# A change to a kernel

A Trainium2 kernel in raw Bass. Each change is traced through the code before it is run; then its result is given, and at the end why.

## The inputs

From the reference program:

~~~python
D_MODEL = 1024
BATCH = 1
SEQ = 1024
DEPTH = 2
CHUNK = 64
Q_BLOCK = 128
RMS_EPS = 1e-6
N_BUCKETS = 32
MAX_DISTANCE = 128
A_HEADS = 4
A_HEAD_DIM = 64
A_V_DIM = 2 * A_HEAD_DIM
A_WIDTH = A_HEADS * A_V_DIM
B_HEADS = 8
B_HEAD_DIM = 64
B_WIDTH = B_HEADS * B_HEAD_DIM
IDX_HEADS = 8
IDX_DIM = 64
TOPK_MAX = 256
BIAS_HEADS = A_HEADS + B_HEADS
L0_WIDTH = A_WIDTH + B_WIDTH
L0_SIZES = (A_HEADS * 2 * A_HEAD_DIM, A_HEADS * 2 * A_HEAD_DIM, A_WIDTH,
            B_WIDTH, B_HEAD_DIM, B_HEAD_DIM,
            IDX_HEADS * IDX_DIM, IDX_DIM, IDX_HEADS,
            L0_WIDTH)
L0_COLS = sum(L0_SIZES)
C_HEADS = 16
C_NOPE = 64
C_ROPE = 32
C_V = 64
Q_LORA = 384
KV_LORA = 256
C_WIDTH = C_HEADS * C_V
ROPE_THETA = 10000.0
L1_SIZES = (Q_LORA, KV_LORA, C_ROPE, C_WIDTH)
L1_COLS = sum(L1_SIZES)
N_EVEN = (DEPTH + 1) // 2
N_ODD = DEPTH // 2
DEPTH_2 = 1
HEAD_DIM = 64
MIX_WIDTH = D_MODEL
ATTN_WIDTH = MIX_WIDTH // 2
FOURIER_WIDTH = MIX_WIDTH - ATTN_WIDTH
Q_PER_KV = 4
def setup_inputs(seed=0):
    out = dict(first_inputs(seed))
    for name, value in second_inputs(seed + 1).items():
        if name != "x":
            out[name + "_2"] = value
    return out
def setup_inputs(seed=0):
    import zlib
    import numpy as np
    out = dict(_drawn_inputs(seed))
    spreads = {}
    factors = {'e_norm': 3.543,
     'e_lam_k1': 5.14,
     'e_lam_q2': 5.408,
     'e_subln': 7.591,
     'o_norm': 8.0,
     'o_q_norm': 8.0,
     'o_kv_norm': 8.0,
     'final_norm': 2.769,
     'rel_bias_2': 4.604,
     'b_ada_2': 3.554,
     'norm_mix_g_2': 8.0,
     'norm_ffn_g_2': 8.0,
     'b_fourier_2': 8.0,
     'q_norm_g_2': 8.0,
     'k_norm_g_2': 8.0,
     'sink_2': 8.0}
    for name, (base, spread) in spreads.items():
        noise = np.random.default_rng([zlib.crc32(name.encode()), seed]).standard_normal(out[name].shape)
        drawn = base * np.exp(spread * noise) if base else spread * noise
        out[name] = __import__('jax').numpy.asarray(drawn.astype(out[name].dtype))
    for name, factor in factors.items():
        out[name] = (out[name] * factor).astype(out[name].dtype)
    return out
~~~

## The kernel

This version passes the check below. Parts that the changes do not touch are left out, as marked.

~~~python
import math
from contextlib import ExitStack
import numpy as np
import concourse.bass as bass
from concourse import mybir
F32 = mybir.dt.float32
# ... lines 7 to 12 stand in the diff
P = 128
SEQ = 1024
D = 1024
NB = SEQ // P
KD = D // P
EPS = 1e-6
NEG = -1.0e30
TAKEN = -3.0e38
CHUNK = 64
TOPK = 256
# ... lines 23 to 31 left out
class Core:
    def __init__(self, nc, ctx):
        self.nc, self.ctx = nc, ctx
        self.scope = ctx
        self.taken = []
    def sb(self, name, shape, dtype=F32):
        return self.scope.enter_context(self.nc.sbuf_tensor(name, shape, dtype))
    def sem(self, name):
        self.taken.append(self.nc.alloc_semaphore(name=name))
        return self.taken[-1]
# ... lines 42 to 49 left out
    def dram(self, name, shape):
        return self.nc.dram_tensor(name, shape, F32).ap()
class Chain:
    def __init__(self, core, name):
        self.sem, self.n, self.eng = core.sem(name), 0, None
# ... lines 55 to 63 stand in the diff
    def __init__(self, k, a, t, onehot, band, lamv, lamp):
        self.nc, self.a, self.t, self.onehot, self.band, self.lamv, self.lamp = k.nc, a, t, onehot, band, lamv, lamp
        self.tab1 = k.sb("tab1", [32, 12])
        self.tab2 = k.sb("tab2", [32, 8])
        self.far = k.sb("tab_far", [12, 1])
        self.lamd = k.sb("lamd", [P, 4])
        self.in_, self.lam_in, self.pe_ = k.sem("tb_in"), k.sem("tb_lam_in"), k.sem("tb_pe")
        self.dot, self.ex, self.ready = k.sem("tb_dot"), k.sem("tb_exp"), k.sem("tb_rows")
        self.link = Chain(k, "tb_chain")
    def load(self, e):
        a, in_ = self.a, self.in_
        e.dma_start(self.t.ident[:], a["c_ident"]).then_inc(in_, 16)
        e.dma_start(self.onehot, a["c_onehot"]).then_inc(in_, 16)
        e.dma_start(self.tab1[:], a["rel_bias"]).then_inc(in_, 16)
        e.dma_start(self.tab2[:], a["rel_bias_2"]).then_inc(in_, 16)
        e.dma_start(self.band, a["c_band"]).then_inc(in_, 16)
    def load_lambda(self, e):
        for i, n in enumerate(("e_lam_q1", "e_lam_k1", "e_lam_q2", "e_lam_k2")):
# ... lines 82 to 87 left out
    def dve_rows(self, e):
        nc, link, ps, rows_ = self.nc, self.link, self.t.ps, self.t.bias_rows
        link.eng = e
# ... lines 91 to 94 left out
    def dve_dots(self, e):
        nc, link = self.nc, self.link
        e.wait_ge(self.lam_in, 64)
        for i in range(2):
            ins = nc.vector.tensor_tensor_reduce(out=self.lamp, in0=self.lamv[:, 2 * i, :], in1=self.lamv[:, 2 * i + 1, :],
                                                 scale=1.0, scalar=0.0, op0=ALU.mult, op1=ALU.add,
                                                 accum_out=self.lamd[:, i:i + 1])
# ... lines 102 to 106 left out
        nc, link, neg = self.nc, self.link, self.t.neglam
# ... lines 108 to 110 left out
class Norm:
    BUFS = 3
    def __init__(self, k, tag, t, src, gain, hT, ndim=D, keep=None, banks=range(4), xbuf=None, junk=None):
# ... lines 114 to 122 left out
        self.junk = k.sb(f"{tag}_junk", [P, ndim])[:] if junk is None else junk
# ... lines 124 to 132 left out
        self.link = Chain(k, f"{tag}_chain")
# ... lines 134 to 137 left out
    def load(self, e, b):
        last = b - self.BUFS
        if last >= 0:
            e.wait_ge(self.turned, (last + 1) * self.NG)
        e.dma_start(self.X(b), self.src[b * P:(b + 1) * P, :]).then_inc(self.x_in[b % self.BUFS], 16)
    def act(self, e, b):
# ... lines 144 to 151 left out
        self.nc.scalar.activation(self.junk, self.X(b), ACT.Square, accum_out=self.stat[:, 0, col]).then_inc(self.squares, 1)
# ... lines 153 to 155 left out
    def dve(self, e):
        for _ in self.dve_steps(e):
            pass
    def dve_steps(self, e):
        nc, link, stat = self.nc, self.link, self.stat
        link.eng = e
# ... lines 162 to 171 left out
    def move(self, e, b):
        for i, (c, n) in enumerate(self.parts):
# ... lines 174 to 178 left out
    def pe(self, e, b):
        e.wait_ge(self.scaled, b + 1)
        for i, (c, n) in enumerate(self.parts):
# ... lines 182 to 188 left out
class SummedNorm:
    BANKS, NG = 4, 2
    def __init__(self, k, tag, t, src, gain, split, whole, xbuf, last, early, mod=None, twice=False):
        self.early = early
        self.nc, self.t, self.src, self.gain, self.split, self.whole = k.nc, t, src, gain, split, whole
        self.xbuf, self.last, self.mod, self.twice = xbuf, last, mod, twice
        self.x_in = k.sems(f"{tag}_xin", len(xbuf))
        self.gcol = k.sb(f"{tag}_g", [P, KD])
        self.eps = k.sb(f"{tag}_eps", [P, 1])
        self.warm = k.sb(f"{tag}_warm", [P, 1])
        self.stat = k.sb(f"{tag}_stat", [P, 3, NB])
        self.g_in, self.eps_set, self.sums = k.sem(f"{tag}_gin"), k.sem(f"{tag}_eps"), k.sem(f"{tag}_sums")
        self.root, self.scaled = k.sem(f"{tag}_root"), k.sem(f"{tag}_scaled")
        self.turned, self.moved = k.sem(f"{tag}_turned"), k.sem(f"{tag}_moved")
        self.highs, self.done = k.sem(f"{tag}_highs"), k.sem(f"{tag}_lows")
        self.link = Chain(k, f"{tag}_chain")
# ... lines 205 to 208 left out
    def load(self, e, b):
        n = len(self.xbuf)
        if b == 0:
            return
        if b >= n:
            e.wait_ge(self.turned, (b - n + 1) * self.NG)
        e.dma_start(self.X(b), self.src[b * P:(b + 1) * P, :]).then_inc(self.x_in[b % n], 16)
# ... lines 216 to 222 left out
    def dve_roots(self, e):
        V, link, t, stat = self.nc.vector, self.link, self.t, self.stat
        link.eng = e
# ... lines 226 to 244 left out
    def dve_scale_first(self, e):
        e.wait_ge(self.early, 16)
# ... lines 247 to 283 left out
class RowSums:
    def __init__(self, k, tag, t, junk, x=None, gain=None, gain_in=None):
        self.nc, self.t, self.junk, self.x, self.gain, self.gain_in = k.nc, t, junk, x, gain, gain_in
        self.squared, self.weighted = k.sem(f"{tag}_rows_squared"), k.sem(f"{tag}_rows_weighted")
    def square(self, out, rows, i, col):
        return self.nc.scalar.activation(out, rows, ACT.Square, accum_out=self.t.sums[:, i, col:col + 1])
    def act(self, e, at, m, i):
        y, col = at.y[m % 2][:], at.order[m]
        if self.gain is None:
            e.wait_ge(at.y_done, m + 1)
            self.square(self.junk[0], y, 0, col).then_inc(self.squared, 1)
# ... lines 295 to 300 left out
    def act_half(self, e, at, i):
# ... lines 302 to 306 left out
        self.square(self.junk[0][:, c], at.y[m % 2][:, c], 0, col)
        if self.gain is not None:
            e.wait_ge(self.weighted, m + i + 1)
            self.square(self.junk[1][:, c], self.x(m)[:, c], 1, col)
    def dve(self, e, at, m):
        if self.gain is not None:
            e.wait_ge(self.gain_in, 16)
            e.wait_ge(at.y_done, m + 1)
            self.nc.vector.tensor_tensor(self.x(m), at.y[m % 2][:], self.gain, ALU.mult).then_inc(self.weighted, 1)
# ... lines 316 to 320 left out
class Strip:
    def __init__(self, kind, n, loads, put, slot=None, tile=None, of=None):
        self.kind, self.n, self.loads, self.put, self.slot, self.tile, self.of = kind, n, loads, put, slot, tile, of
        self.wide = -(-n // P)
        self.groups = {"T": 2 * self.wide, "K": NB, "X": 2}[kind]
# ... lines 326 to 329 left out
class Projection:
    def __init__(self, k, tag, t, hT, kc, strips, wbuf, banks, norm=None, sequence=None):
# ... lines 332 to 336 left out
        self.sequence = sequence or [(i, j) for i, s in enumerate(strips) for j in range(s.groups)]
        self.turn = {item: g for g, item in enumerate(self.sequence)}
        self.slot = [i % 2 if s.slot is None else s.slot for i, s in enumerate(strips)]
        self.end = [1 + max(self.turn[i, j] for j in range(s.groups)) for i, s in enumerate(strips)]
# ... lines 341 to 346 left out
    def load(self, e, i):
        if self.free[i]:
            e.wait_ge(self.made, self.free[i])
        slot = self.slot[i]
        for c, ap in self.strips[i].loads:
            e.dma_start(self.w[slot][:, :, c:c + ap.shape[1]], rows(ap)).then_inc(self.w_in[slot], 16)
    def sp(self, e, after=(), before=None):
# ... lines 354 to 381 left out
    def pe_group(self, e, i, j):
# ... lines 383 to 385 left out
        if s.kind == "X":
            e.wait_ge(self.put, max(self.turn[s.of, j], g - len(self.banks)) + 1)
# ... lines 388 to 423 left out
class SplitProjection(Projection):
    def __init__(self, k, tag, t, strips, wide, raw, banks, norm, high_at, sequence=None):
        high = [k.sb(f"{tag}_wh{i}", [P, KD, n], F32R) for i, n in enumerate(wide)]
        Projection.__init__(self, k, tag, t, None, KD, strips, high, banks, norm, sequence)
        self.raw, self.high_at = raw, high_at
        self.low = [k.sb(f"{tag}_wl{i}", [P, KD, n], F32R) for i, n in enumerate(wide)]
        self.raw_in, self.highs, self.lows = k.sems(f"{tag}_raw_in", 2), k.sem(f"{tag}_w_highs"), k.sem(f"{tag}_w_lows")
    def load(self, e, i):
        for half in range(2):
            self.load_half(e, i, half)
# ... lines 434 to 537 left out
class GateTurnedSpill:
    def __init__(self, k, tag, gateT_d, tile=None):
        self.nc = k.nc
        self.tile = tile or [k.sb(f"{tag}_g{i}", [P, 512])[:] for i in range(2)]
        self.ready = k.sem(f"{tag}_gready")
        self.stored = k.lasting_sems(f"{tag}_gst", 2)
        self.gateT_d = gateT_d
# ... lines 545 to 562 left out
class Map:
    def __init__(self, lhsT, rhs, width, adds, sink=None, stage=None):
        self.lhsT, self.rhs, self.width, self.adds, self.sink, self.stage = lhsT, rhs, width, adds, sink, stage
class Pair:
    def __init__(self, block, maps, values, chunk=None, joined=False, out=None, after=None):
        self.block, self.maps, self.values, self.chunk, self.joined = block, maps, values, chunk, joined
        self.out, self.after = out, after
        self.width = maps[0].width
        self.nk = self.width // P
        self.groups = [(c, min(4, self.nk - c)) for c in range(0, self.nk, 4)]
        self.sides = (0,) if joined else (0, 1)
class Turn:
    def __init__(self, n, engine, moved, slot, used):
        self.n, self.bank, self.engine, self.moved, self.slot, self.used = n, 4 + n % 2, engine, moved, slot, used
class PairAttention:
    def __init__(self, k, tag, t, pairs, scale, tiled, lhs_out, w_out, w_in, gate_in, add_end, q_ready=None, mover=None,
# ... lines 579 to 585 left out
        sb, sem = k.sb, k.sem
        width = max(u.width for u in pairs)
# ... lines 588 to 595 left out
        self.over = tiles.get("over") or [sb(f"{tag}_over{i}", [P, P]) for i in range(2)]
# ... lines 597 to 606 left out
        self.link = Chain(k, f"{tag}_dve_chain")
# ... lines 608 to 651 left out
        n, at = divmod(u, self.per)
# ... lines 653 to 799 left out
    def act_exp(self, e, u, side):
# ... lines 801 to 807 left out
        nc.scalar.activation(self.p[2 * (u % 2) + side][:, 0:pair.width], self.S(u, side)[:, 0:pair.width], ACT.Exp,
                             bias=self.stat[:, 1, s], scale=self.scale,
                             accum_out=self.stat[:, 2, s]).then_inc(self.exped, 1)
# ... lines 811 to 850 left out
        nc, link, st, pair = self.k.nc, self.link, self.stat, self.pairs[u]
# ... lines 852 to 854 left out
        S, top, far = self.S(u, side), st[:, 0, s], None
# ... lines 856 to 880 left out
    def dve_norm(self, e, u, side):
        nc, link, st, pair = self.k.nc, self.link, self.stat, self.pairs[u]
        v = 2 * u + side
        s, p = slice(v % 8, v % 8 + 1), self.p[2 * (u % 2) + side][:, 0:pair.width]
        if pair.joined:
            if side == 0:
                return
            s0, p0 = slice((v - 1) % 8, (v - 1) % 8 + 1), self.p[2 * (u % 2)][:, 0:pair.width]
# ... lines 889 to 901 left out
        nc.vector.tensor_copy(self.over[u % 2][:].rearrange("p (i n) -> p i n", i=2),
# ... lines 903 to 927 left out
    def dve(self, e):
        self.link.eng = e
# ... lines 930 to 982 left out
class OutSplit:
    FIRST = KD // 2
    def __init__(self, k, t, first, fixed, still):
# ... lines 986 to 999 left out
    def load(self, e, w):
        for i in range(2):
            e.dma_start(self.raw[:, 2 * i:2 * i + 2, :], rows(w)[:, self.FIRST + 2 * i:self.FIRST + 2 * i + 2, :]).then_inc(self.raw_in[i], 16)
    def pe(self, e, n, h, c):
# ... lines 1004 to 1012 left out
        for part, (x, w) in enumerate(((xh, wh), (xh, wl), (xl, wh))):
# ... lines 1014 to 1036 left out
    def dve(self, e, at, u):
        if u < KD // 2:
            e.wait_ge(self.highs, u + 1)
            self.nc.vector.tensor_tensor(self.low[:, u, :], self.raw[:, u, :], self.high[:, u, :].bitcast(F32), ALU.subtract).then_inc(self.lows, 1)
        elif u % at.per == 0:
            self.dve_mix(e, at, u // at.per - 1)
        if u % at.per == at.per - 1:
            n = u // at.per
            e.wait_ge(self.fixed_highs, n + 1)
            self.nc.vector.tensor_tensor(self.fixed_l[:], self.fixed(at.order[n]), self.fixed_h[:].bitcast(F32), ALU.subtract).then_inc(self.fixed_lows, 1)
class RowLogits:
    TURN, COL, CONST = 2, 384, 256
    def __init__(self, k, a, t, gain, y):
# ... lines 1050 to 1060 left out
        self.junk, self.warm = k.sb("r_junk", [P, D]), k.sb("r_warm", [P, 1])
        self.g_in, self.ready, self.routed, self.squared = (k.sem(f"r_{n}") for n in ("g_in", "ready", "routed", "squared"))
        self.turned, self.act_moved, self.dve_moved = k.sem("r_turned"), k.sem("r_act_moved"), k.sem("r_dve_moved")
        self.link = Chain(k, "r_gain_chain")
# ... lines 1065 to 1067 left out
    def load(self, e):
        e.dma_start(self.wr[:], rows(self.a["w_router_2"][0])).then_inc(self.g_in, 16)
        e.dma_start(self.gain[:], self.a["norm_ffn_g_2_col"]).then_inc(self.g_in, 16)
    def dve_start(self, e):
        V, t = self.nc.vector, self.t
        self.link.eng = e
# ... lines 1074 to 1086 left out
    def turn(self, bank, y, i):
# ... lines 1088 to 1097 left out
    def pe(self, e, at, u):
        b = u // at.per - 2
        if b >= 0 and u % at.per == self.TURN:
            e.wait_ge(at.y_done, b + 1)
            for i in range(2):
# ... lines 1103 to 1105 left out
                self.turn(x.bank, self.y[b], i).then_inc(at.turned, 1)
# ... lines 1107 to 1125 left out
    def pe_end(self, e, at):
# ... lines 1127 to 1130 left out
        for i in range(2):
            self.turn(i, self.y[NB - 2], i).then_inc(self.turned, 1)
        at.pe_pieces(e, last[KD:KD + 4])
        e.wait_ge(*at.ended(0))
        self.turn(2, self.y[NB - 1], 0).then_inc(self.turned, 1)
# ... lines 1136 to 1142 left out
        self.turn(3, self.y[NB - 1], 1).then_inc(self.turned, 1)
# ... lines 1144 to 1147 left out
    def square(self, e, b, part=slice(0, D), col=None):
        e.wait_ge(self.squared, b)
        col = self.place(b) if col is None else col
        return self.nc.scalar.activation(self.junk[:, part], self.y[b][:, part], ACT.Square, accum_out=self.t.sums[:, 1, col:col + 1])
# ... lines 1152 to 1180 left out
        e.wait_ge(self.turned, 4)
        self.nc.vector.tensor_copy(*self.moved(NB - 1, 3, 1)).then_inc(self.dve_moved, 1)
def offset_bias(tensor_ap, heads, first, n):
    return bass.AP(tensor_ap.tensor, heads[0] * P * REL_LEN + REL_ZERO - first,
# ... lines 1185 to 1190 stand in the diff
    SEL_AT[_b] = _at
    _at += (_b + 1) * P
SEL_LEN = _at
EARLY0, EARLY1 = 1664, 776
def layer0(k, a, t):
    with ExitStack() as persist:
        k.scope = persist
        t.bias_rows = k.sb("bias_rows", [P, REL_LEN])
        with ExitStack() as first:
            k.scope = first
            early = IndexRoom(k)
# ... lines 1202 to 1209 left out
        sel = k.sb("sel", [P, SEL_LEN])
        with ExitStack() as proj:
            k.scope = proj
            gate = layer0_project(k, a, t, early, qaT, kaT, va, qbT, kb, vw, sel, bias)
        return layer0_attend(k, a, t, qaT, kaT, va, qbT, kb, vw, sel, bias, gate)
class IndexRoom:
    def __init__(self, k):
        self.qiT = k.sb("qiT", [P, 4, SEQ])
        self.ki = k.sb("ki", [P, 1, SEQ])
        self.turned = k.sb("l0_turned", [P, SEQ])
        self.relu = [k.sb(f"l0_relu{i}", [P, SEQ]) for i in range(2)]
        self.slot = [k.sb(f"l0_w2{part}", [P, KD, 256], F32R) for part in "hl"]
        self.key_high = k.sb("l0_wkh", [P, KD, 72], F32R)
        self.eps, self.warm = k.sb("n0_eps", [P, 1]), k.sb("n0_warm", [P, 1])
        self.stat = k.sb("n0_stat", [P, 3, NB])
        k.sb("l0_kb_rest", [P, SEQ - KD * 72 - 40])
        self.x = [k.sb(f"l0_x{i}", [P, D]) for i in range(2)]
# ... lines 1227 to 1232 stand in the diff
        self.nc, self.t, self.src, self.gain, self.x = k.nc, t, src, gain, room.x
        self.gains, self.junk = room.relu[0][:], room.turned[:]
        self.split = [k.sb(f"l0_hT{part}", [P, KD, SEQ], F32R) for part in "hl"]
        self.eps, self.warm, self.stat = room.eps, room.warm, room.stat
        self.x_in = k.sems("n0_xin", len(self.x))
        self.g_in, self.eps_set, self.squares, self.root = k.sem("n0_gin"), k.sem("n0_eps"), k.sem("n0_sq"), k.sem("n0_root")
        self.scaled, self.turned = k.sem("n0_scaled"), k.sem("n0_turned")
        self.highs, self.done = k.sem("n0_highs"), k.sem("n0_lows")
        self.link = Chain(k, "n0_chain")
# ... lines 1242 to 1245 left out
    def load(self, e, b):
        n = len(self.x)
        if b >= n:
            e.wait_ge(self.turned, (b - n + 1) * self.NG)
        e.dma_start(self.X(b), self.src[b * P:(b + 1) * P, :]).then_inc(self.x_in[b % n], 16)
    def act_square(self, e, b):
# ... lines 1252 to 1258 left out
        self.nc.scalar.activation(self.junk, self.X(b), ACT.Square, accum_out=self.stat[:, 0, col]).then_inc(self.squares, 1)
# ... lines 1260 to 1293 left out
class SplitStrips:
    BANKS = range(4, 8)
    def __init__(self, k, t, norm, strips, slots, raw, own, sequence):
        self.k, self.t, self.norm, self.strips, self.slots, self.raw = k, t, norm, strips, slots, raw
        self.turn = {item: g for g, item in enumerate(sequence)}
        weighted = [i for i, s in enumerate(strips) if s.kind != "X"]
        self.place = {i: n for n, i in enumerate(weighted)}
        self.room = {i: n for n, i in enumerate(i for i in weighted if i not in own)}
        self.own = own
        self.earlier = {i: max((x for x in self.room if x < i), default=None) for i in self.room}
        end = [1 + max(self.turn[i, j] for j in range(s.groups)) for i, s in enumerate(strips)]
        self.free = {i: max((end[x] for x in weighted if x < i and strips[x].slot == strips[i].slot), default=0) for i in weighted}
        self.raw_in, self.own_in = k.sems("l0_raw_in", 2), k.sem("l0_own_in")
        self.made, self.put, self.highs, self.lows = (k.sem(f"l0_{n}") for n in ("made", "put", "w_highs", "w_lows"))
    def load_own(self, e, i):
        e.dma_start(self.own[i], rows(self.strips[i].loads[0][1])).then_inc(self.own_in, 16)
    def load(self, e, i):
        s, of = self.strips[i], rows(self.strips[i].loads[0][1])
        for half in range(2):
            if self.earlier[i] is not None:
                e.wait_ge(self.lows, 2 * self.place[self.earlier[i]] + half + 1)
            e.dma_start(self.raw[half][:, :, 0:s.n], of[:, half * KD // 2:(half + 1) * KD // 2, :]).then_inc(self.raw_in[half], 16)
# ... lines 1316 to 1319 left out
    def act_high(self, e, i):
# ... lines 1321 to 1323 left out
        for half in range(2):
# ... lines 1325 to 1327 left out
            else:
                e.wait_ge(self.raw_in[half], 16 * (self.room[i] + 1))
# ... lines 1330 to 1336 left out
    def pe_group(self, e, i, j):
        nc, s, g = self.k.nc, self.strips[i], self.turn[i, j]
        bank = self.BANKS[g % 4]
        if s.kind == "X":
            e.wait_ge(self.put, max(self.turn[s.of, j], g - 4) + 1)
# ... lines 1342 to 1350 left out
        for c in range(KD):
# ... lines 1352 to 1362 left out
            for n, (lhs, rhs) in enumerate(products):
                last = nc.tensor.matmul(out, lhs, rhs, start=c + n == 0, stop=c == KD - 1 and n == 2)
        last.then_inc(self.made, 1)
    def act_group(self, e, i, j):
        s, g = self.strips[i], self.turn[i, j]
        e.wait_ge(self.made, g + 1)
        s.put(e, s.at(j), self.t.ps[:, self.BANKS[g % 4], 0:{"T": 512, "K": s.n, "X": 4 * s.n}[s.kind]]).then_inc(self.put, 1)
class GateStrips:
    def __init__(self, k, tile, gateT_d):
        self.nc, self.tile, self.gateT_d = k.nc, tile, gateT_d
        self.ready, self.stored = k.sem("l0_gready"), k.lasting_sems("l0_gst", 2)
# ... lines 1374 to 1393 left out
def layer0_project(k, a, t, early, qaT, kaT, va, qbT, kb, vw, sel, bias):
    nc = k.nc
    qiT, ki, relu = early.qiT, early.ki, early.relu
    W = a["e_w_in"][0]
    col = lambda c, n: [(0, W[:, c:c + n])]
    tables = Tables(k, a, t, sel[0:32, 0:REL_LEN], sel[0:8, REL_LEN:2 * REL_LEN], sel[:, 1024:1280].rearrange("p (i n) -> p i n", n=A_DIM), sel[:, 1280:1344])
    norm = SplitNorm(k, t, a["x"][0], a["e_norm"], early)
    slots = [[k.sb(f"l0_w{i}{part}", [P, KD, 256], F32R) for part in "hl"] for i in range(2)]
# ... lines 1402 to 1413 stand in the diff
        e.dma_start(t.rel_rows_d[0:12], t.bias_rows[0:12, :]).then_inc(rows_sent, 16)
        e.dma_start(t.rel_rows_d[12:20], t.bias_rows[32:40, :]).then_inc(rows_sent, 16)
    def spread_rows(e, n):
        table, h = divmod(4 * n, 12)
# ... lines 1418 to 1422 left out
    VA0, KI, QI0, QI1, VA1, KB, QA0, QA1, G0, G1, KA0, KA1, QB0, QB1, G2, G3, WI, VB = range(18)
    strips = [
# ... lines 1425 to 1429 left out
        Strip("T", P, col(2048, P), put_twice(nc, kb, 64, early.turned), 2),
# ... lines 1431 to 1441 left out
        Strip("X", 64, [], put_turned(nc, vw, 0, 64), 2, early.turned, KB),
# ... lines 1443 to 1448 left out
    sequence = [*high(VA0), *high(KI), *norms(0, 1), *group(VA0, 0), *norms(2), *high(QI0), *group(VA0, 1), *norms(3),
# ... lines 1450 to 1458 left out
                *all_of(KA0), *high(QB0), *all_of(KA1), *high(QB1), *all_of(QB0), *high(G2), *all_of(QB1), *high(G3),
                *all_of(G2), *all_of(G3)]
    pr = SplitStrips(k, t, norm, strips, slots, raw, {KI: early.key_raw}, [x for what, x in sequence if what == "group"])
    def dve_add(e, n):
        score, part = sel[:, SEL_AT[SMALL]:SEL_AT[SMALL] + (SMALL + 1) * P], relu[n % 2][:, 0:(SMALL + 1) * P]
        e.wait_ge(cut, n + 1)
        if n == 0:
            e.wait_ge(pr.put, pr.turn[WI, 0] + 1)
            link(nc.vector.tensor_scalar(minus[:], vw[:, SMALL, 64:72], -1.0, None, ALU.mult))
            nc.vector.tensor_scalar(score, part, minus[:, 0:1], None, ALU.mult).then_inc(used, 1)
        else:
            e.wait_ge(used, n)
            nc.vector.scalar_tensor_tensor(score, part, minus[:, n:n + 1], score, ALU.mult, ALU.add).then_inc(used, 1)
    def act_weigh(e, n):
# ... lines 1473 to 1475 left out
        if h == 0:
            e.wait_ge(pr.put, pr.turn[WI, b // 4] + 1)
        nc.scalar.activation(part, part, ACT.Copy, scale=vw[:, b, 64 + h:65 + h]).then_inc(weighed, 1)
    def pool_add(e, n):
        b, h = work[n]
        score, part = sel[:, SEL_AT[b]:SEL_AT[b] + (b + 1) * P], relu[n % 2][:, 0:(b + 1) * P]
        e.wait_ge(weighed, n - 7)
        e.wait_ge(used, n)
        if h == 0:
            nc.gpsimd.tensor_copy(score, part).then_inc(used, 1)
        else:
            nc.gpsimd.tensor_tensor(score, score, part, ALU.add).then_inc(used, 1)
    with ExitStack() as s:
        block = s.enter_context(nc.Block())
        @block.sync
        def _(e):
# ... lines 1492 to 1509 left out
            for n, i in enumerate((QA1, G0, G1, KA0)):
                spread_rows(e, n)
                pr.load(e, i)
            spread_rows(e, 4)
            gate.store(e, 0)
            pr.load(e, KA1)
# ... lines 1516 to 1527 stand in the diff
        def _(e):
            for what, n in sequence:
                if what == "high":
                    pr.pool_low(e, n)
# ... lines 1532 to 1537 left out
            nc.gpsimd.memset(bias[0:CHUNK, :, P + CHUNK:2 * P], NEG)
            e.wait_ge(rel_out[1], 32)
        @block.tensor
        def _(e):
            tables.pe(e)
            for what, n in sequence:
                if what == "norm":
                    norm.pe(e, n)
                elif what == "group":
                    if pr.turn[n] < 2:
                        e.wait_ge(tables.ready, 2)
                    pr.pe_group(e, *n)
                elif what == "logits" and n % 2 == 0:
# ... lines 1551 to 1555 left out
                    if b in (SMALL, NB // 2):
                        e.wait_ge(pr.put, pr.turn[QI0 if h < 4 else QI1, 2 * (b // 4) + h // 2 % 2] + 1)
                    width = (b + 1) * P
                    for c in range(0, width, 512):
                        c1 = min(c + 512, width)
                        for d in range(2):
# ... lines 1562 to 1564 left out
                            if c1 == width:
                                last.then_inc(logits, 1)
        @block.scalar
        def _(e):
# ... lines 1569 to 1571 left out
            for what, n in sequence:
# ... lines 1573 to 1584 left out
                else:
# ... lines 1586 to 1588 left out
                    width = (work[n][0] + 1) * P
                    nc.scalar.activation(relu[n % 2][:, 0:width],
                                         t.ps[:, 2 * (n % 2):2 * (n % 2) + 2, :].rearrange("p b n -> p (b n)")[:, 0:width],
                                         ACT.Relu).then_inc(cut, 1)
                    if n >= 8:
                        act_weigh(e, n)
        @block.vector
# ... lines 1596 to 1607 stand in the diff
                    link(nc.vector.match_replace(line, best[:], line, TAKEN))
                link(nc.vector.tensor_scalar(score, score, TAKEN / 2, NEG, ALU.is_lt if few else ALU.is_gt, ALU.mult))
            nc.vector.memset(norm.eps[:], EPS).then_inc(norm.eps_set, 1)
            norm.dve_scale(e, 0)
# ... lines 1612 to 1616 left out
                    norm.dve_scale(e, b + 2)
            tables.dve_dots(e)
            for n in range(8):
                dve_add(e, n)
# ... lines 1621 to 1627 stand in the diff
    with ExitStack() as scope:
        k.scope = scope
        wo = k.sb("l0_wo", [P, KD, D])
        xb = [k.sb(f"l0_xb{i}", [P, D]) for i in range(2)]
# ... lines 1632 to 1640 left out
        early = k.lasting_sems("l0_early", 1)[0]
        def near(h, b):
            return (0, bias[:, h, P:2 * P]) if b == 0 else ((b - 1) * P, bias[:, h, :])
        def squares(e, n, h):
# ... lines 1645 to 1649 left out
            link(V.tensor_tensor_reduce(out=sq[:], in0=part, in1=part, scale=1.0, scalar=0.0,
                                        op0=ALU.mult, op1=ALU.add, accum_out=ms[:, 0, h:h + 1]))
            if h == A_HEADS - 1:
                link(V.tensor_scalar(x, ms[:, 0, :], 1.0 / A_V, EPS, ALU.mult, ALU.add))
                link(V.tensor_scalar(z.bitcast(I32), x.bitcast(I32), 1, None, ALU.logical_shift_right))
                V.tensor_scalar(y.bitcast(I32), z.bitcast(I32), -1.0, float(0x5F3759DF), ALU.mult, ALU.add).then_inc(squared, 1)
# ... lines 1656 to 1658 left out
            def link(ins):
                nonlocal ops
                ops += 1
                ins.then_inc(done, 1)
                e.wait_ge(done, ops)
# ... lines 1664 to 1672 left out
        for n, b in enumerate(order):
# ... lines 1674 to 1680 left out
            for c in range(B_HEADS // 2):
                maps = []
                for i, r in enumerate(halves):
                    adds = [near(A_HEADS + 2 * c + i, b)]
                    if b in SEL_AT:
                        adds.append((0, sel[:, SEL_AT[b]:SEL_AT[b] + w]))
# ... lines 1687 to 1691 left out
        at = PairAttention(k, "a0", t, pairs, A_DIM ** -0.5, True, lambda n, b, c: at.mixT[n % 2][:, c, :], wo,
                           (w_in, 16), g_in, add_end, gate=gT, heads=A_HEADS, gain=subln, gained=gained,
                           sums=RowSums(k, "l0", t, [k.sb("l0_junk", [P, D])[:]]))
# ... lines 1695 to 1698 left out
        def _(e):
# ... lines 1700 to 1704 left out
            for n, b in enumerate(order):
# ... lines 1706 to 1714 left out
            e.dma_start(early_rows, t.x1_d[order[0] * P:(order[0] + 1) * P, :]).then_inc(early, 16)
# ... lines 1716 to 1735 left out
        at.early, at.early_rows = early, early_rows
        return at
def layer1(k, a, t, before):
    nc = k.nc
    KQ, KK = Q_LORA // P, KV_LORA // P
    with ExitStack() as persist:
# ... lines 1742 to 1746 left out
        early = Ahead(k, a, raw)
        with ExitStack() as proj:
            k.scope = proj
            gate = layer1_project(k, a, t, proj, lat, qlT, klT, raw, early, before)
        k.scope = persist
        return layer1_attend(k, a, t, lat, qlT, klT, raw, gate, early)
class Ahead:
    def __init__(self, k, a, raw):
        self.nc, self.a = k.nc, a
        self.cos, self.sin = (k.sb(f"h_{n}", [P, NB, C_ROPE // 2]) for n in ("cos", "sin"))
        self.c = k.sb("ada_c", [P, KD])
        flat = [x[:].rearrange("p c n -> p (c n)") for x in raw]
        self.wqr = flat[0][:, 0:3 * 512].rearrange("p (c n) -> p c n", n=512)
        self.wv = flat[1].rearrange("p (c n) -> p c n", n=C_HEADS * C_V)
        self.rope_in, self.wqr_in, self.wv_in = k.sem("h_rope_in"), k.sem("h_wqr_in"), k.sem("h_wv_in")
        self.c_in, self.silu = k.sem("ada_c_in"), k.sem("ada_silu")
# ... lines 1763 to 1777 left out
def layer1_project(k, a, t, scope, lat, qlT, klT, raw, early, before):
# ... lines 1779 to 1785 left out
    norm = SummedNorm(k, "n1", t, t.x1_d, a["o_norm_col"], hT, whole, [before.early_rows, *xbuf], before.order[NB - 1], before.early)
    flat = [x.rearrange("p c n -> p (c n)") for x in norm.whole]
    gate = GateTurnedSpill(k, "l1", t.gateT_d, [flat[0][:, 0:512], flat[0][:, 512:1024]])
    nq = Norm(k, "nq", t, None, a["o_q_norm_col"], qlT, Q_LORA, lat[:, :, 0:Q_LORA], junk=flat[1][:, 0:Q_LORA])
    nkv = Norm(k, "nkv", t, None, a["o_kv_norm_col"], klT, KV_LORA, lat[:, :, Q_LORA:Q_LORA + KV_LORA], junk=flat[1][:, 512:512 + KV_LORA])
    NK, NV, G0, G1 = range(4)
    pr = SplitProjection(k, "l1", t, [
        Strip("K", nl // 2, [(0, W[:, 0:nl // 2])], put_K(nc, lat, 0, nl // 2)),
        Strip("K", nl // 2, [(0, W[:, nl // 2:nl])], put_K(nc, lat, nl // 2, nl)),
        Strip("T", 512, [(0, W[:, nl:nl + 512])], gate.put(0)),
        Strip("T", 512, [(0, W[:, nl + 512:nl + 1024])], gate.put(1)),
    ], (512, 512), raw, range(4, 8), norm, {(4,): 1, (1, 3): G0, (G0, 1): G1})
    k.sb("n1_x0", [P, D])
    with ExitStack() as s:
        block = s.enter_context(nc.Block())
        @block.sync
        def _(e):
# ... lines 1803 to 1805 left out
            early.load_tables(e)
            gate.store(e, 0)
            e.wait_ge(pr.lows, 2 * G1 + 1)
            early.load_rope_weights(e)
            e.wait_ge(pr.lows, 2 * G1 + 2)
            early.load_value_weights(e)
# ... lines 1812 to 1835 left out
        def _(e):
# ... lines 1837 to 1848 left out
            early.act(e)
    return gate
class Modulation:
    PARTS = 16
    BANK, COL = 6, 256
    def __init__(self, k, a, t, early):
        self.nc, self.t, self.W, self.bias = k.nc, t, a["w_ada_2"][0], a["b_ada_2_col"]
        self.n = 6 * D // self.PARTS
        self.steps = self.PARTS * KD // 2
        self.w = [k.sb(f"ada_w{i}", [P, 2, self.n]) for i in range(2)]
        self.acc = [k.sb(f"ada_acc{i}", [P, self.n]) for i in range(2)]
        self.c, self.silu = early.c, early.silu
        self.b_col = k.sb("ada_bcol", [P, 6 * KD])
        self.ones = k.sb("ada_ones", [P, 1])
        self.w_in = k.sems("ada_in", 2)
        self.done, self.ops = k.sem("ada_done"), 0
        self.b_in, self.one = k.sem("ada_b_in"), k.sem("ada_one")
        self.whole, self.summed = k.sem("ada_whole"), k.sem("ada_summed")
    def load(self, e, i):
        part, c = i // 4, i % 4 * 2
        e.dma_start(self.w[i % 2][:], rows(self.W[c * P:(c + 2) * P, part * self.n:(part + 1) * self.n])).then_inc(self.w_in[i % 2], 16)
# ... lines 1870 to 1905 left out
    def dve(self, e):
        e.wait_ge(self.b_in, 16)
        e.wait_ge(self.summed, self.PARTS)
        self.nc.vector.tensor_tensor(self.t.mod[:], self.t.ps[:, self.BANK, self.COL:self.COL + 6 * KD], self.b_col[:], ALU.add)
class HeadPairs:
    def __init__(self, k, a, t, lat, qlT, klT, raw, gate, early):
        self.k, self.nc, self.a, self.t, self.gate = k, k.nc, a, t, gate
        self.cos, self.sin, self.rope_in, self.wqr_in, self.wv_in = early.cos, early.sin, early.rope_in, early.wqr_in, early.wv_in
        sb, sem = k.sb, k.sem
        flat = lambda x: x[:].rearrange("p c n -> p (c n)")
        room, self.qlT, self.klT = flat(lat), qlT, klT
        self.lat = lat
        ql, kl, raw0, raw1 = flat(qlT), flat(klT), flat(raw[0]), flat(raw[1])
        self.p = [room[:, i * SEQ:(i + 1) * SEQ] for i in range(4)]
        self.rot = room[:, 0:4 * 2 * P].rearrange("p (i n) -> p i n", i=4)
        self.gT = room[:, 4 * SEQ:5 * SEQ].rearrange("p (j n) -> p j n", n=P)
        self.over = [room[:, 5 * SEQ + i * P:5 * SEQ + (i + 1) * P] for i in range(2)]
# ... lines 1923 to 1930 left out
        self.room = [raw0[:, 0:D], raw0[:, D:2 * D], raw1[:, 0:D], raw1[:, D:2 * D]]
# ... lines 1932 to 1967 left out
        self.y_stored, self.early = k.lasting_sems("h_y_stored", 2), k.lasting_sems("h_early", 1)[0]
        self.early_rows, self.order = raw0[:, EARLY1:EARLY1 + D], list(range(NB))
        self.link = Chain(k, "h_dve_chain")
# ... lines 1971 to 1988 left out
    def width(self, u):
# ... lines 1990 to 2030 left out
    def load_wo(self, e, i):
# ... lines 2032 to 2035 left out
        e.dma_start(self.room[i % 4], self.a["o_w_o"][0][i * P:(i + 1) * P, :]).then_inc(self.wo_in[i % 4], 16)
    def sp(self, e):
# ... lines 2038 to 2059 left out
        for m in range(NB):
# ... lines 2061 to 2066 left out
            if m == 1:
                e.dma_start(self.early_rows, t.x2_d[0:P, :]).then_inc(self.early, 16)
# ... lines 2069 to 2251 left out
    def act_exp(self, e, u, side):
# ... lines 2253 to 2258 left out
        self.nc.scalar.activation(p[:, 0:w].rearrange("p (i n) -> p i n", i=2) if w > 512 else p[:, 0:w], self.S(u, side), ACT.Exp,
                                  bias=self.stat[:, 1, s], scale=C_DIM ** -0.5, accum_out=self.stat[:, 2, s]).then_inc(self.exped, 1)
# ... lines 2261 to 2283 left out
    def act_square(self, of, i, col, cols=None):
        junk = self.t.ps[:, 4 - 4 * i:6 - 4 * i, :].rearrange("p b n -> p (b n)")[:, cols] if cols else self.t.ps[:, 4:6, :].rearrange("p b n -> p (b n)")
        return self.nc.scalar.activation(junk, of, ACT.Square, accum_out=self.t.sums[:, i, col:col + 1])
# ... lines 2287 to 2404 left out
        V, link, h = self.nc.vector, self.link, C_ROPE // 2
# ... lines 2406 to 2412 left out
        V, link, st = self.nc.vector, self.link, self.stat
# ... lines 2414 to 2459 left out
        self.link.eng = e
# ... lines 2461 to 2539 left out
    def pool(self, e, ada):
# ... lines 2541 to 2546 left out
        for i in range(NB):
# ... lines 2548 to 2550 left out
            pool.tensor_copy(self.wo[0][i], self.room[i % 4]).then_inc(self.wo_high, 1)
            e.wait_ge(self.wo_high, i + 1)
            pool.tensor_tensor(self.wo[1][i], self.room[i % 4], self.wo[0][i].bitcast(F32), ALU.subtract).then_inc(self.wo_low, 1)
# ... lines 2554 to 2558 left out
        at = HeadPairs(k, a, t, lat, qlT, klT, raw, gate, early)
# ... lines 2560 to 2578 left out
class ModulationRows:
    NM = 6 * KD
    def __init__(self, k, t):
        self.nc, self.t = k.nc, t
        self.m_row = k.sb("mod_rows", [self.NM, P])
        self.turned, self.moved, self.out = (k.sem(f"mod_{n}") for n in ("turned", "moved", "out"))
# ... lines 2585 to 2594 left out
def mixing(k, a, t, ufT, qtok, gain, before):
    with ExitStack() as persist:
# ... lines 2597 to 2606 left out
        room = [x[:].rearrange("p c n -> p (c n)") for x in raw]
# ... lines 2608 to 2627 left out
def mixing_project(k, a, t, scope, before, ufT, qtok, v, qT, kk, raw, bd, small, bcol):
# ... lines 2629 to 2644 left out
    pr = SplitProjection(k, "m", t, [
        Strip("K", 384, [(0, W[:, 512:896])], put_K(nc, qtok, 0, 384)),
        Strip("K", 384, [(0, W[:, 896:1280])], put_qkv),
        Strip("T", 512, [(0, W[:, 0:512])], put_T(nc, ufT)),
    ], (512, 384), raw, range(4, 8), norm, {(4,): QKV, (QKV, 1): U},
        [(i, j) for i in (Q, QKV) for j in range(NB)] + by_pair)
# ... lines 2651 to 2659 left out
    link = Chain(k, "f_chain")
# ... lines 2661 to 2680 left out
    def _(e):
        def turn(b):
# ... lines 2683 to 2735 left out
    def _(e):
        link.eng = e
# ... lines 2738 to 2740 left out
        for b in range(NB):
            e.wait_ge(pr.put, pr.turn[QKV, b] + 1)
# ... lines 2743 to 2763 left out
        for p in range(4):
            e.wait_ge(pr.put, pr.turn[U, 4 + p] + 1)
# ... lines 2766 to 2883 left out
        at = PairAttention(k, "a2", t, pairs, W_DIM ** -0.5, True,
                           None, None,
                           (w_in, 32), None, add_end, mover=lambda side: "dve" if side else "act", tiles={"y": keep}, rows=router, split=split,
                           aside=lambda e, u: router.pe_beside(e, at, u))
        added = k.sem("w_added")
        at.end = added, 0
# ... lines 2890 to 2934 left out
def experts(k, a, t, ufT, qtok, gain, keep, at):
    with ExitStack() as persist:
# ... lines 2937 to 2940 left out
        room = qtok[:].rearrange("p c n -> p (c n)")
        gathered = k.sem("x_gathered")
        def gather(x):
            k.nc.gpsimd.indirect_dma_start(room[:, 0:D], None, t.xn_d, bass.IndirectOffsetOnAxis(ap=token[:, x:x + 1], axis=0)).then_inc(gathered, 16)
# ... lines 2945 to 2947 left out
class ExpertWeights:
# ... lines 2949 to 2951 left out
    def __init__(self, k, a):
        self.nc = k.nc
        self.mats = [a["w_gate_2"][0], a["w_up_2"][0], a["w_down_2"][0]]
        self.N = 6 * EXPERTS
        self.raw = [k.sb(f"x_raw{i}", [P, self.HK, FF])[:] for i in range(self.SLOTS)]
        self.k = k
        self.w = [[k.sb(f"x_w{i}{part}", [P, self.HK, FF], F32R) for part in "hl"] for i in range(self.SLOTS)]
        self.w_in = k.sems("x_w_in", self.RAWS)
        self.high_made = k.sem("x_w_high")
        self.split = k.sem("x_w_split")
        self.used = k.sem("x_w_used")
# ... lines 2963 to 2968 left out
    def load(self, e, n, m, x):
        half = slice((n % 2) * self.HK * P, (n % 2 + 1) * self.HK * P)
        src = self.mats[m][x, half, :] if isinstance(x, int) else self.mats[m][bass.ds(x, 1), half, :].rearrange("a b c -> (a b) c")
        e.dma_start(self.raw[n % self.RAWS], rows(src)).then_inc(self.w_in[n % self.RAWS], 16)
# ... lines 2973 to 3010 left out
        link = Chain(k, "r_chain")
# ... lines 3012 to 3092 left out
def expert_stage(k, a, t, gate_w, token, gain, weights, room, gather, gathered):
# ... lines 3094 to 3099 left out
    with ExitStack() as scope:
# ... lines 3101 to 3109 left out
        small, scattered = k.sem("x_small"), k.sem("x_scattered")
# ... lines 3111 to 3117 left out
        def _(e):
            e.dma_start(g2[:], t.mod_d[5 * D:6 * D].unsqueeze(0).broadcast_to([P, D])).then_inc(small, 16)
# ... lines 3120 to 3290 left out
        def _(e):
# ... lines 3292 to 3318 left out
            def result(x):
# ... lines 3320 to 3322 left out
                else:
                    e.wait_ge(small, 16)
# ... lines 3325 to 3351 left out
            for i in range(2):
                nc.vector.tensor_scalar(halves[:, i:i + 1], place[:, 0:1], 2.0, float(i), ALU.mult, ALU.add).then_inc(placed, 1)
# ... lines 3354 to 3375 left out
def constants():
# ... lines 3377 to 3387 left out
    turn = 2 * np.pi * (np.arange(64)[:, None] * np.arange(64)[None, :] % 64) / 64
# ... lines 3389 to 3392 left out
    turn = 2 * np.pi * (np.arange(SEQ // 4)[:, None] * freq[None, :] % SEQ) / SEQ
# ... lines 3394 to 3401 left out
        at = layer0(k, a, t)
        k.clear_semaphores()
        at = layer1(k, a, t, at)
# ... lines 3405 to 3409 left out
        keep, at = mixing(k, a, t, ufT, qtok, gain, at)
# ... lines 3411 to 3431 left out
~~~

## The check

Each version is built for the chip and then run in the instruction-level simulator with its race detector on. The run must end, and the outputs must be finite and agree with the reference within bounds. A version can fail by a data race, a semaphore race, a deadlock, NaN or inf, wrong values, a read of memory that it has not written, or a refusal by the build. The simulator fills memory that was never written with NaN and refuses most reads of bytes that still belong to an earlier tile.

## Change 1, to the kernel above

~~~diff
--- before.py
+++ after.py
@@ -7,6 +7,7 @@
 F32R = mybir.dt.float32r
 I32 = mybir.dt.int32
 U32 = mybir.dt.uint32
+BF16 = mybir.dt.bfloat16
 ALU = mybir.AluOpType
 ACT = mybir.ActivationFunctionType
 AX = mybir.AxisListType
@@ -55,9 +56,11 @@
     def note(self, ins):
         self.n += 1
         ins.then_inc(self.sem, 1)
+    def wait(self):
+        self.eng.wait_ge(self.sem, self.n)
     def __call__(self, ins):
         self.note(ins)
-        self.eng.wait_ge(self.sem, self.n)
+        self.wait()
 def rows(ap):
     return ap.rearrange("(k p) n -> p k n", p=P)
 class Tables:
@@ -1185,6 +1188,7 @@
                    [[REL_LEN - 1, P], [P * REL_LEN, len(heads)], [1, n]])
 SEL_BLOCKS = range(TOPK // P, NB)
 SMALL = TOPK // P
+BY_BITS = (NB - 2, NB - 1)
 SEL_AT = {}
 _at = 0
 for _b in SEL_BLOCKS:
@@ -1227,6 +1231,40 @@
         self.key_low = k.sb("l0_wkl", [P, KD, 72], F32R)
         self.x.append(self.relu[1])
         self.key_raw = self.ki[:, 0, 0:KD * 72].rearrange("p (k n) -> p k n", n=72)
+class Threshold:
+    def __init__(self, k, blocks, link, junk, room, small):
+        self.nc, self.link, self.blocks, self.room = k.nc, link, blocks, room
+        n, at = len(blocks), [sum((b + 1) * P for b in blocks[:j]) for j in range(len(blocks) + 1)]
+        self.junk = [junk[:, at[j]:at[j + 1]] for j in range(n)]
+        self.count, self.least, turn, key = (small[:, i * n:i * n + n] for i in range(4))
+        self.turn, self.key, self.value = turn.bitcast(I32), key.bitcast(I32), key
+        self.found = k.sem("l0_found")
+    def score(self, sel, b):
+        return sel[:, SEL_AT[b]:SEL_AT[b] + (b + 1) * P]
+    def reach(self, sel, least, op):
+        for j, b in enumerate(self.blocks):
+            self.link.note(self.nc.vector.tensor_scalar(self.junk[j], self.score(sel, b), least(j), 0.0, op, ALU.add,
+                                                        accum_out=self.count[:, j:j + 1]))
+        self.link.wait()
+    def dve(self, sel):
+        nc, link = self.nc, self.link
+        value = lambda j: self.value[:, j:j + 1]
+        self.reach(sel, lambda j: 0.0, ALU.is_ge)
+        link(nc.vector.tensor_scalar(self.turn, self.count, TOPK - 0.5, -1.0, ALU.is_lt, ALU.mult))
+        link(nc.vector.tensor_scalar(self.key, self.turn, 1 << 30, None, ALU.bitwise_xor))
+        for bit in reversed(range(31)):
+            self.reach(sel, value, ALU.is_ge)
+            link(nc.vector.tensor_scalar(self.turn, self.count, TOPK - 0.5, float(1 << bit), ALU.is_lt, ALU.mult))
+            link(nc.vector.scalar_tensor_tensor(self.key, self.turn, 1 << bit >> 1, self.key, ALU.bitwise_xor, ALU.bitwise_xor))
+        self.reach(sel, value, ALU.is_gt)
+        link(nc.vector.tensor_scalar(self.least, self.count, -2.0, 2.0 * TOPK, ALU.mult, ALU.add))
+        for j, b in enumerate(self.blocks):
+            score, same, over = self.score(sel, b), self.junk[j], self.room[:, 0:(b + 1) * P]
+            link(nc.vector.tensor_scalar(same, score, value(j), None, ALU.is_equal))
+            link(nc.vector.tensor_tensor_scan(over, same, same, 0.0, ALU.add, ALU.add))
+            link(nc.vector.scalar_tensor_tensor(over, over, self.least[:, j:j + 1], same, ALU.is_gt, ALU.mult))
+            link(nc.vector.scalar_tensor_tensor(score, score, value(j), over, ALU.is_lt, ALU.max))
+            nc.vector.tensor_scalar(score, score, NEG, None, ALU.mult).then_inc(self.found, 1)
 class SplitNorm:
     NG = 2
     def __init__(self, k, t, src, gain, room):
@@ -1402,12 +1440,13 @@
     slots += [early.slot, [early.key_high, early.key_low]]
     raw = [k.sb(f"l0_raw{i}", [P, KD // 2, 256]) for i in range(2)]
     gate = GateStrips(k, [t.bias_rows[:], k.sb("l0_gate", [P, 512])[:]], t.gateT_d)
+    link = Chain(k, "l0_dve")
     best, minus = k.sb("l0_best", [P, 8]), k.sb("l0_minus", [P, 8])
+    threshold = Threshold(k, BY_BITS, link, early.x[0][:, 16:].bitcast(BF16), early.x[1], minus)
     last_sel = sel[:, SEL_AT[NB - 1]:SEL_AT[NB - 1] + SEQ]
     logits, cut, used = k.sem("l0_logits"), k.sem("l0_relu"), k.sem("l0_relu_used")
     rows_sent = k.sem("l0_rows_sent")
     b_in, rel_out, weighed = k.sem("l0_bias_in"), k.sems("l0_rel_out", 2), k.sem("l0_weighed")
-    link = Chain(k, "l0_dve")
     work = [(b, h) for b in SEL_BLOCKS for h in range(8)]
     def rows_to_dram(e):
         e.wait_ge(tables.ready, 2)
@@ -1516,12 +1555,13 @@
             gate.store(e, 1)
             pr.load(e, QB0)
             pr.load(e, QB1)
+            pr.load(e, G2)
+            pr.load(e, G3)
             e.wait_ge(rel_out[0], 48)
             e.wait_ge(norm.turned, NB * norm.NG)
             e.wait_ge(pr.made, pr.turn[KI, 1] + 1)
+            e.wait_ge(threshold.found, len(BY_BITS))
             e.dma_start(bias[:, :, :], offset_bias(t.rel1_d, range(12), P, 2 * P)).then_inc(b_in, 16)
-            pr.load(e, G2)
-            pr.load(e, G3)
             gate.store(e, 2)
             gate.store(e, 3)
         @block.gpsimd
@@ -1596,12 +1636,14 @@
         def _(e):
             link.eng = norm.link.eng = e
             ROUNDS = lambda b: (P if b == SMALL else TOPK) // 8
-            def top_k(b):
+            def hide(b):
                 width = (b + 1) * P
                 score = sel[:, SEL_AT[b]:SEL_AT[b] + width]
-                few = b == SMALL
                 e.wait_ge(used, 8 * (SEL_BLOCKS.index(b) + 1))
-                link(nc.vector.memset(score[0:64, width - CHUNK:width], -NEG if few else NEG))
+                link(nc.vector.memset(score[0:64, width - CHUNK:width], -NEG if b == SMALL else NEG))
+                return score
+            def top_k(b):
+                score, few = hide(b), b == SMALL
                 line = score[:, ::-1] if few else score
                 for _ in range(ROUNDS(b)):
                     link(nc.vector.max(best[:], line))
@@ -1621,7 +1663,11 @@
             top_k(SMALL)
             tables.dve_lambda(e)
             for b in SEL_BLOCKS[1:]:
-                top_k(b)
+                if b not in BY_BITS:
+                    top_k(b)
+            for b in BY_BITS:
+                hide(b)
+            threshold.dve(sel)
     return gate
 def layer0_attend(k, a, t, qaT, kaT, va, qbT, kb, vw, sel, bias, gate):
     nc = k.nc
~~~

### Trace

1. Hunks in order.
- `BF16` is added.
- `Chain.note`/`wait` are split; `__call__` is unchanged in effect.
- `BY_BITS = (6, 7)`.
- New class `Threshold`: semaphore `l0_found`, `junk`, `room`, `small`, and DVE work on `sel`.
- `link` moves earlier. `threshold` takes junk = `early.x[0][:, 16:]` as bf16, room = `early.x[1]`, small = `minus`.
- Sync queue: loads G2 and G3 move ahead of the waits; a wait `found >= 2` is added before the `bias` DMA.
- `top_k` is split into `hide` and `top_k`.
- Blocks 6 and 7 leave `top_k` and go through `hide` and `threshold.dve`.

2. Shapes. n = 2 and `at = [0, 896, 1920]`. `x[0][:, 16:]` is 1008 fp32 = 2016 bf16, so junk[0] = 0:896 and junk[1] = 896:1920 fit; the start is byte 64. `minus` is [P, 8]: count 0:2, least 2:4, turn 4:6, key 6:8. `over` is 896 or 1024 wide in `x[1]` of width 1024. `SEL_AT` = {2:0, 3:384, 4:896, 5:1536, 6:2304, 7:3200}, and `SEL_LEN` = 4224 holds the last block. No new SBUF tensor is allocated.

3. Is `minus` still in use when `threshold` overwrites it? Its readers are the `dve_add` instructions n = 0..7 on DVE, each with `.then_inc(used, 1)`. `hide(6)` waits `used >= 8*(4+1) = 40` and `hide(7)` waits `used >= 48`. `used` counts a chain (`wait_ge(used, n)` before each add), so 48 covers all eight DVE adds and all forty pool adds. The write-after-read is closed by that wait.

4. First writes under the name `minus`. `count` comes from `accum_out` in the first `reach`, `turn` from the next instruction, `key` from `turn ^ (1 << 30)`, `least` after the loop. Each precedes its first read through `link`. In `reach` the two notes write disjoint junk and count columns, then `link.wait()` waits for both. The memsets in `hide` are linked before the first `reach`.

5. Reuse of `x[0]` and `x[1]`. `room.x` has three buffers, so blocks 0, 3, 6 use `x[0]` and 1, 4, 7 use `x[1]`. The other users are the load, ACT's square, DVE's in-place `dve_scale` and PE's transposes in `norm.pe`. The chain to DVE: `used >= 48` needs `weighed` for n = 47 (`wait_ge(weighed, n - 7)` = 40), which follows the ACT relu of n = 47, which follows PE's `logits` for block 7. These need QI groups over columns 512..1023 (`pr.put` wait at `b == NB // 2`), which need the split norm of blocks 4..7, which needs all their transposes finished. The wait lines in `pe_group` for the norm are left out, but the passing data flow requires them. So all reads of `x` finish before the first junk write.

6. Why the new wait before the `bias` DMA? The allocation of `bias` (lines 1202 to 1209) is left out. The existing waits `norm.turned >= NB * NG` and `pr.made` for KI show that `bias` reuses `IndexRoom` bytes, namely `x` and `key_low`. Counting floats from `key_high`: 576 + eps, warm, stat in the reserved 40 + `l0_kb_rest` 408 = 1024. So `key_high` starts a 1024 region, and `x[0]` starts right after it. `bias` is 12 × 256 = 3072 floats. If it lies over x[0], x[1] and `key_low` onward, the `found >= 2` wait orders it. `found` is raised by the last instruction of each block, and all junk and room accesses of block 7 are linked before its increment, so 2 covers them.

7. Do other tensors alias x? The `16:` offset skips the first 16 floats of `x[0]`. `vw` takes [P, 8, 72+] written by `put_turned` and WI puts on ACT. Whether `vw`, `kb` or `va` overlay `x` is in the left-out lines. One more writer: `nc.gpsimd.memset(bias[0:CHUNK, :, P + CHUNK:2 * P], NEG)`. It must follow the DMA that overwrites `bias`, through `b_in`, in lines 1532 to 1537, left out; that ordering carries `found` along. Room `x[1]` is used from column 0, with no skip.

8. Deadlock? The sync queue now blocks on `found`. DVE needs `used = 48`, hence pool adds, ACT and PE logits. The sequence ends with `high(G2)`, `all_of(QB1)`, `high(G3)`, `all_of(G2)`, `all_of(G3)`; those of G2 and G3 need loads G2 and G3, now issued before the wait. Load G2 waits `lows` of QB1, load G3 `lows` of G2, both from `pool_low` in sequence order, which depend on ACT `highs` and earlier groups, not on `found`. `gate.store(e, 2)` and `3` stay behind `found`; ACT's gate put for G3 may wait on a store of its tile. With two tiles and stores 0, 1 issued before, puts beyond wait for stores 2, 3, which wait for `found`. That is a cycle only if logits work for n ≤ 47 comes after G2 in the sequence; the printed tail `*all_of(G2), *all_of(G3)` holds none. No cycle shows.

9. The bit search. If fewer than 256 scores are ≥ 0, turn = int(-1.0) = 0xFFFFFFFF and key = 0xBFFFFFFF (about -2.0); else key = 0x40000000 (2.0). Positive case, bit 30: too few → turn = 1<<30, key = 0 ^ (1<<29); enough → key = 0x60000000. Standard descent. Negative case: key 0xBFFFFFFF too few → xor bit 30 gives 0xFFFFFFFF, xor bit 29 gives 0xDFFFFFFF = about -3.7e19, a finite, lower value; enough → 0x9FFFFFFF, nearer zero. Monotone. At bit 0, `1 << 0 >> 1` = 0, so only the test bit is undone. Positive top: 0x60000000 ≈ 3.7e19 is never reached by 256 scores, so bit 29 is cleared and no NaN pattern arises. Negative: -3.7e19 is reached by all unmasked scores (at least 832), so key never moves into 0xFF8…. `float(1 << bit)` is a power of two, exact in fp32 and inside int32.

10. Ties. `same` is 0/1 in bf16, exact. The scan computes state + same + same, so `over` = 2 × running count in fp32. `least` = 2(256 − count_gt). Ties past the quota give 1; `max(score < v, over)` times NEG masks the rest, keeping earliest indices. This matches the old mask of 0 for chosen and NEG otherwise. A threshold of exactly zero ends at key 0, which `is_equal` matches for both signed zeros.

11. Legality. The bitwise instructions use int32 on all tensors and both ops bitwise. The Trainium skill (DVE: scalar operands, raw-bit mode) says an immediate in raw-bit mode is a raw 32-bit pattern and that xor is exact. The passing code shows an int shift immediate and a float-to-int32 write. The accumulator target `count` is fp32, avoiding the int32 rejection on that page. A bf16 main output with an fp32 accumulator, and the encoding of an integer immediate in `scalar_tensor_tensor`, rest on the builder; the Trainium skill does not say. All inputs start at partition 0.

12. Block end: the last DVE write to `sel` raises `found`, and the sync queue waits on it inside this block.

13. Weighing: no certain fault shows in the printed lines. The riskiest access is junk and room over bytes that `bias` takes later, closed by `e.wait_ge(threshold.found, len(BY_BITS))`. Remaining risks are a builder refusal and a stale-tile read of `x` under unseen aliasing. The forecast is a pass.

Verdict before the run: it passes the check (chance of passing: 62 in 100).

### Result

The version passed the check. It also gave the right result on a Trainium2 chip.

## Why change 1 passed

A near version failed with a data race:

~~~text
RaceCondition: Single-core race (core 0)
WRITE(l0_x0) without proper synchronization with prior op WRITE(l0_x0) which is DVE instruction #286, but this WRITE is only synchronized with DVE instructions through #285.
Prior Instruction I-3660 : DVE TensorScalarPtr wait:S[l0_dve]>=235 out=[dt.bfloat16@l0_x0_set+32:[[2048, 128], [1, 896]], dt.float32@l0_minus_set:[[8, 128], [1, 1]]] in=[dt.float32@sel_set+2304:[[4224, 128], [1, 896]], 0, 0] op0=AluOpType.is_ge reverse0=False op1=AluOpType.add reverse1=False apply_transpose=False is_tensor_scalar_addr=False is_scalar_tensor_tensor=False is_tensor_tensor_scan=False negate_second_output=False  update:S[l0_dve]++1
[cut]
~~~

From that version to this one:

~~~diff
--- before.py
+++ after.py
@@ -1234,6 +1234,7 @@
 class Threshold:
     def __init__(self, k, blocks, link, junk, room, small):
-        self.nc, self.link, self.blocks, self.junk, self.room = k.nc, link, blocks, junk, room
-        n = len(blocks)
+        self.nc, self.link, self.blocks, self.room = k.nc, link, blocks, room
+        n, at = len(blocks), [sum((b + 1) * P for b in blocks[:j]) for j in range(len(blocks) + 1)]
+        self.junk = [junk[:, at[j]:at[j + 1]] for j in range(n)]
         self.count, self.least, turn, key = (small[:, i * n:i * n + n] for i in range(4))
         self.turn, self.key, self.value = turn.bitcast(I32), key.bitcast(I32), key
@@ -1243,5 +1244,5 @@
     def reach(self, sel, least, op):
         for j, b in enumerate(self.blocks):
-            self.link.note(self.nc.vector.tensor_scalar(self.junk[:, 0:(b + 1) * P], self.score(sel, b), least(j), 0.0, op, ALU.add,
+            self.link.note(self.nc.vector.tensor_scalar(self.junk[j], self.score(sel, b), least(j), 0.0, op, ALU.add,
                                                         accum_out=self.count[:, j:j + 1]))
         self.link.wait()
@@ -1259,5 +1260,5 @@
         link(nc.vector.tensor_scalar(self.least, self.count, -2.0, 2.0 * TOPK, ALU.mult, ALU.add))
         for j, b in enumerate(self.blocks):
-            score, same, over = self.score(sel, b), self.junk[:, 0:(b + 1) * P], self.room[:, 0:(b + 1) * P]
+            score, same, over = self.score(sel, b), self.junk[j], self.room[:, 0:(b + 1) * P]
             link(nc.vector.tensor_scalar(same, score, value(j), None, ALU.is_equal))
             link(nc.vector.tensor_tensor_scan(over, same, same, 0.0, ALU.add, ALU.add))
@@ -1442,5 +1443,5 @@
     link = Chain(k, "l0_dve")
     best, minus = k.sb("l0_best", [P, 8]), k.sb("l0_minus", [P, 8])
-    threshold = Threshold(k, BY_BITS, link, early.x[0][:, 16:16 + SEQ // 2].bitcast(BF16), early.x[1], minus)
+    threshold = Threshold(k, BY_BITS, link, early.x[0][:, 16:].bitcast(BF16), early.x[1], minus)
     last_sel = sel[:, SEL_AT[NB - 1]:SEL_AT[NB - 1] + SEQ]
     logits, cut, used = k.sem("l0_logits"), k.sem("l0_relu"), k.sem("l0_relu_used")
~~~

The tightest place is `reach`. It issues one `tensor_scalar` per block with `self.link.note(...)` and waits only after the loop, at `self.link.wait()`, so no semaphore wait stands between the two instructions. They must therefore write disjoint bytes. `self.junk = [junk[:, at[j]:at[j + 1]] for j in range(n)]` gives block 6 the bf16 columns 0:896 and block 7 the columns 896:1920. The wider view `early.x[0][:, 16:]` holds 2016 bf16 columns, so both fit. `count[:, j:j + 1]` differs per block as well.

The near version wrote `self.junk[:, 0:(b + 1) * P]` for both blocks, 0:896 and 0:1024 of one 1024-column view. The message names the prior write I-3660: 896 bf16 elements at `l0_x0_set+32`, read from `sel_set+2304`, which is block 6 in the `is_ge` pass. The later write, synchronized through #285 but not #286, is cut from the message; the code identifies it as block 7 of the same `reach`, the one DVE write to `x[0]` issued after the prior write and before `self.link.wait()`.

The rule comes from the message: two overlapping writes on DVE need a wait or an explicit drain between them, even in program order. The Trainium skill (VectorE: DVE Perf Modes) measures stale data for a same-engine read after write, not for this write after write. The junk of `reach` is overwritten before any read, so harm on a chip is not shown; that version on a chip: not run.

The trace in hindsight. Step 4 decided it: "the two notes write disjoint junk and count columns, then `link.wait()` waits for both", with the slices from step 2. No step is found false by the result. Steps 5, 6, 7 and 8 rested on left-out lines: the waits in `pe_group`, the placement of `bias`, the wait before the GpSimd memset, and the gate tile waits. Step 6's overlay of `bias` on `x` and `key_low` was a guess. The result settles the open doubts: the build accepts the bf16 output with an fp32 accumulator and the integer immediate in `scalar_tensor_tensor`, no stale read of `x` is reported, and the wait on `found` closes no cycle.

To carry over. When a loop issues several DVE instructions and waits once after the loop, list every output of each, throwaway outputs included, and check that the byte ranges are disjoint and fit the view.
